# A change to a kernel

A Trainium2 kernel in Tile. Each change is traced through the code before it is run; then its result is given, and at the end why.

## The inputs

From the reference program:

~~~python
D_MODEL = 1024
BATCH = 1
SEQ = 256
DEPTH = 1
DEC_BATCH = 8
DEC_SEQ = 4
PAST_LEN = 1024
PAGE_SIZE = 128
D_PLE = 256
A_GROUPS = 4
A_WIDTH = 128
A_CHUNK = 128
A_DIM = A_GROUPS * A_WIDTH
B_HEADS = 8
B_HEAD_DIM = 64
B_DIM = B_HEADS * B_HEAD_DIM
MOBA_BLOCK = 256
MOBA_TOPK = 3
Q_BLOCK = 64
D_FF = 4 * D_MODEL
IN_DIM = 2 * A_DIM + 3 * B_DIM
EPS = 1e-6
kernel_name = "hymba_gmlp_moba_decode_step"
_drawn_inputs = setup_inputs
def setup_inputs(seed: int = 0) -> dict:
    key = jax.random.key(seed)
    ks = jax.random.split(key, 24)
    n_pages = PAST_LEN // PAGE_SIZE
    n_used = DEC_BATCH * n_pages
    n_pool = n_used + (n_used + 3) // 4
    f32 = jnp.float32
    nrm = lambda k, shp, sc: jax.random.normal(k, shp, f32) * sc
    gain = lambda k, shp: 1.0 + 0.05 * jax.random.normal(k, shp, f32)
    page_table = jax.random.permutation(ks[6], n_pool)[:n_used].reshape(DEC_BATCH, n_pages).astype(jnp.int32)
    return {
        "x_prompt": nrm(ks[0], (BATCH, SEQ, D_MODEL), 1.0),
        "x_sample": nrm(ks[1], (DEC_BATCH, DEC_SEQ, D_MODEL), 1.0),
        "p_prompt": nrm(ks[2], (DEPTH, BATCH, SEQ, D_PLE), 1.0),
        "p_sample": nrm(ks[3], (DEPTH, DEC_BATCH, DEC_SEQ, D_PLE), 1.0),
        "cache_k": nrm(ks[4], (DEPTH, n_pool, PAGE_SIZE, B_HEADS, B_HEAD_DIM), 1.0),
        "cache_v": nrm(ks[5], (DEPTH, n_pool, PAGE_SIZE, B_HEADS, B_HEAD_DIM), 1.0),
        "page_table": page_table,
        "ln1": gain(ks[7], (DEPTH, D_MODEL)),
        "w_in": nrm(ks[8], (DEPTH, D_MODEL, IN_DIM), D_MODEL ** -0.5),
        "a_v_norm": gain(ks[9], (DEPTH, A_GROUPS, A_WIDTH)),
        "a_ws": nrm(ks[10], (DEPTH, A_GROUPS, A_CHUNK, A_CHUNK), A_CHUNK ** -0.5),
        "a_bs": gain(ks[11], (DEPTH, A_GROUPS, A_CHUNK)),
        "q_norm": gain(ks[12], (DEPTH, B_HEAD_DIM)),
        "k_norm": gain(ks[13], (DEPTH, B_HEAD_DIM)),
        "w_out": nrm(ks[14], (DEPTH, A_DIM + B_DIM, D_MODEL), (A_DIM + B_DIM) ** -0.5),
        "ln2": gain(ks[15], (DEPTH, D_MODEL)),
        "w_up": nrm(ks[16], (DEPTH, D_MODEL, D_FF), D_MODEL ** -0.5),
        "w_down": nrm(ks[17], (DEPTH, D_FF, D_MODEL), D_FF ** -0.5),
        "ln3": gain(ks[18], (DEPTH, D_MODEL)),
        "w_ple_gate": nrm(ks[19], (DEPTH, D_MODEL, D_MODEL), D_MODEL ** -0.5),
        "w_ple_proj": nrm(ks[20], (DEPTH, D_PLE, D_MODEL), D_PLE ** -0.5),
        "ple_norm": gain(ks[21], (DEPTH, D_MODEL)),
    }
def setup_inputs(seed=0):
    import zlib
    import numpy as np
    out = dict(_drawn_inputs(seed))
    spreads = {}
    factors = {'a_bs': 2.705, 'q_norm': 8.0, 'ln3': 8.0, 'ple_norm': 3.587}
    for name, (base, spread) in spreads.items():
        noise = np.random.default_rng([zlib.crc32(name.encode()), seed]).standard_normal(out[name].shape)
        drawn = base * np.exp(spread * noise) if base else spread * noise
        out[name] = __import__('jax').numpy.asarray(drawn.astype(out[name].dtype))
    for name, factor in factors.items():
        out[name] = (out[name] * factor).astype(out[name].dtype)
    return out
~~~

## The kernel

This version passes the check below.

~~~python
from contextlib import ExitStack
import concourse.bass as bass
import concourse.tile as tile
from concourse import mybir
from concourse._compat import with_exitstack
F32 = mybir.dt.float32
F32R = mybir.dt.float32r
I32 = mybir.dt.int32
AF = mybir.ActivationFunctionType
OP = mybir.AluOpType
AX = mybir.AxisListType
N = 288
NP = 256
NS = 32
D = 1024
EPS = 1e-6
SCALE = 0.125
NEG = -1e30
NRAW = 4
NHI = 3
NKV = 4
NTMP = 10
LEAD = 8.0
N_IN = 20
NPOOL = 80
POOL_PAGES = (1, 4, 7)
ORDER = (
    "q q m q q k k k K k v v K v v a K a a a K u u u V u G G V G G V "
    "A - V A - K K A - K A - K o V o V V V o o O O O O"
).split()
@with_exitstack
def tile_decode_step(ctx: ExitStack, tc: tile.TileContext, w, xT, pT, kT, vP, pt, vec, const, aws, abd, abs_,
                     y_o, k_o, v_o, s_o):
    nc = tc.nc
    ctx.enter_context(tc.manual_schedule())
    pe, act, dve, pool, sp = nc.tensor, nc.scalar, nc.vector, nc.gpsimd, nc.sync
    sb = ctx.enter_context(tc.tile_pool(name="sb", bufs=1))
    ps = ctx.enter_context(tc.tile_pool(name="ps", bufs=1, space=bass.MemoryType.PSUM))
    uid = [0]
    def stile(shape, tag, bufs=1, dt=F32):
        uid[0] += 1
        return sb.tile(shape, dt, name=f"{tag}_{uid[0]}", tag=tag, bufs=bufs)
    def ptile(tag, bufs):
        uid[0] += 1
        return ps.tile([128, 512], F32, name=f"{tag}_{uid[0]}", tag=tag, bufs=bufs)
    def mm_ps():
        return ptile("mm", 3)
    def misc_ps():
        return ptile("misc", 3)
    def s_ps():
        return ptile("S", 2)
    def tmp():
        return stile([128, N], "tmp", NTMP)
    pt_sb = stile([1, 64], "pt", dt=I32)
    vec_sb = stile([128, 38], "vec")
    cst = stile([128, 476], "const")
    aws_sb = stile([128, 4, 128], "aws")
    abd_sb = stile([NS, 4, NS], "abd")
    abs_sb = stile([128, 4, 128], "abs")
    ones = stile([128, 128], "ones")
    eps = stile([128, 1], "eps")
    pool.dma_start(pt_sb, pt)
    pool.dma_start(vec_sb, vec)
    dve.memset(ones, 1.0)
    dve.memset(eps, EPS)
    heps = stile([128, 1], "heps")
    dve.memset(heps, -0.5 * EPS)
    ln1 = lambda k: vec_sb[:, k:k + 1]
    ln2 = lambda k: vec_sb[:, 8 + k:9 + k]
    ln3 = lambda k: vec_sb[:, 16 + k:17 + k]
    plen = lambda k: vec_sb[:, 24 + k:25 + k]
    avn = lambda k: vec_sb[:, 32 + k:33 + k]
    qng = vec_sb[:, 36:37]
    kng = vec_sb[:, 37:38]
    ident = cst[:, 0:128]
    cmask = cst[:, 128:256]
    blk = cst[:, 256:384]
    omask = cst[:, 384:448]
    hmask = cst[:, 448:456]
    sel = cst[:, 456:472]
    iota = cst[:, 472:476]
    h = stile([128, 8, N], "h")
    e = stile([128, 8, N], "e")
    T1 = stile([128, 4 * N], "T1")
    Qbd = stile([128, 4 * N], "T6")
    pool.memset(Qbd, 0.0)
    Qb = Qbd[:, :1024].rearrange("p (j b q h) -> p j b q h", j=4, b=8, q=4, h=8)
    NW = w.shape[0]
    raw, hi, lo = {}, {}, {}
    def load_w(c, parts=1):
        if c >= NW:
            return
        raw[c] = stile([128, 1024], "raw", NRAW)
        n = 1024 // parts
        for i in range(parts):
            sp.dma_start(raw[c][:, n * i:n * i + n], w[c][:, n * i:n * i + n])
    def split_hi(c, a=0, b=1024):
        if c >= NW:
            return
        if a == 0:
            hi[c] = stile([128, 1024], "hi", NHI, F32R)
        act.activation(hi[c][:, a:b], raw[c][:, a:b], AF.Copy)
    def split_lo(c, a=0, b=1024):
        if c >= NW:
            return
        if a == 0:
            lo[c] = stile([128, 1024], "lo", NHI, F32R)
        dve.tensor_tensor(lo[c][:, a:b], raw[c][:, a:b], hi[c][:, a:b].bitcast(F32), OP.subtract)
    kvt = {}
    pace = {"pe": 0.0, "dma": 0.0, "page": 0, "used": 0}
    def load_pages(us, tile_needed=-1):
        pace["pe"] += us
        while pace["page"] < 128:
            t, i = divmod(pace["page"], 8)
            if t >= pace["used"] + NKV or (t > tile_needed and pace["dma"] >= pace["pe"] + LEAD):
                return
            if i == 0:
                kvt[t] = stile([128, 4096], "kv", NKV)
            g, kind, n = t // 8, (t // 4) % 2, t % 4
            b4, j = i // 2, i % 2
            eng = pool if i in POOL_PAGES else sp
            idx = (4 * g + b4) * 8 + 2 * n + j
            page = eng.value_load(pt_sb[0:1, idx:idx + 1], min_val=0, max_val=NPOOL - 1)
            src = (vP if kind else kT)[bass.ds(page, 1)].rearrange("o p f -> p (o f)")
            eng.dma_start(kvt[t][:, 512 * i:512 * (i + 1)], src)
            pace["page"] += 1
            pace["dma"] += 0.73
    pending = []
    def resume(gen):
        r = next(gen, None)
        if r is not None:
            pending.append([r, gen])
    def due(n):
        while True:
            q = next((q for q in pending if q[0] == n), None)
            if q is None:
                return
            pending.remove(q)
            resume(q[1])
    def step(unit=None, weights=None, us=2.95):
        if weights is not None:
            split_hi(weights + 2)
        for q in pending:
            q[0] = q[0] - 1 if q[0] else 0
            if q[0] == 0:
                q[0] = -1
        due(-1)
        if unit is not None:
            resume(unit)
        if weights is not None:
            split_lo(weights + 2)
            load_w(weights + 2 + NRAW)
            pace["dma"] += 1.46
        load_pages(us)
        due(0)
    def drain():
        while pending:
            step()
    def mm3(out, wh, wl, xh, xl, start, stop):
        pe.matmul(out, lhsT=wh, rhs=xh, start=start, stop=False)
        pe.matmul(out, lhsT=wh, rhs=xl, start=False, stop=False)
        pe.matmul(out, lhsT=wl, rhs=xh, start=False, stop=stop)
    def split(dh, dl, src, scale=None):
        if scale is None:
            act.activation(dh, src, AF.Copy)
            dve.tensor_tensor(dl, src, dh.bitcast(F32), OP.subtract)
        else:
            act.activation(dh, src, AF.Copy, scale=scale)
            dve.scalar_tensor_tensor(dl, src, scale, dh.bitcast(F32), OP.mult, OP.subtract)
    def stat(src, lhsT):
        p = misc_ps()
        pe.matmul(p[:, :N], lhsT=lhsT, rhs=src, start=True, stop=True)
        return p[:, :N]
    def rsqrt_act(ss, count):
        y, v, y2 = tmp(), tmp(), tmp()
        act.activation(y, ss, AF.Abs_reciprocal_sqrt, bias=eps, scale=1.0 / count)
        act.activation(v, ss, AF.Identity, bias=heps, scale=-0.5 / count)
        act.activation(y2, y, AF.Square)
        return y, v, y2
    def rsqrt_dve(r, y, v, y2):
        dve.tensor_tensor(v, v, y2, OP.mult)
        dve.scalar_tensor_tensor(r, v, 1.5, y, OP.add, OP.mult)
    def g_rstd(name, acc):
        t = rsqrt_act(stat(acc, ones), D)
        yield 0
        st[name] = stile([128, N], "rs", 2)
        rsqrt_dve(st[name], *t)
    st = {}
    def k8(c, A, B, p=None):
        p = mm_ps() if p is None else p
        for k in range(8):
            s = slice(128 * k, 128 * k + 128)
            mm3(p[:, :N], hi[c][:, s], lo[c][:, s], A[:, k], B[:, k], k == 0, k == 7)
        return p[:, :N]
    p_sb = stile([128, 2, N], "T5")
    sp.dma_start(p_sb, pT)
    load_w(0, 2)
    sp.dma_start(h[:, 0:4], xT[:, 0:4])
    load_w(1)
    sp.dma_start(h[:, 4:8], xT[:, 4:8])
    load_w(2, 2)
    load_w(3)
    pool.dma_start(cst, const)
    ph = T1[:, :2 * N].bitcast(F32R).rearrange("p (k n) -> p k n", k=2)
    pl = T1[:, 2 * N:].bitcast(F32R).rearrange("p (k n) -> p k n", k=2)
    split(ph, pl, p_sb)
    for i in range(2):
        split_hi(0, 512 * i, 512 * i + 512)
        split_lo(0, 512 * i, 512 * i + 512)
    load_w(4)
    Ah = stile([128, 8, N], "Ah", dt=F32R)
    Al = stile([128, 8, N], "Al", dt=F32R)
    sqx = [stile([128, 4, N], "T2"), stile([128, 4, N], "T3")]
    xacc = [tmp(), tmp()]
    def x_split(i):
        for k in range(4 * i, 4 * i + 4):
            split(Ah[:, k], Al[:, k], h[:, k], ln1(k))
    ep = []
    def u_p(c):
        for j in range(4):
            p = [mm_ps, mm_ps, s_ps, misc_ps][j]()
            ep.append(p)
            for k in range(2):
                s = slice(512 * k + 128 * j, 512 * k + 128 * j + 128)
                mm3(p[:, :N], hi[c][:, s], lo[c][:, s], ph[:, k], pl[:, k], k == 0, k == 1)
    def e_copy(a, b):
        for m in range(a, b):
            act.activation(e[:, m], ep[m][:, :N], AF.Copy)
    u_p(0)
    x_split(0)
    split_hi(1)
    split_lo(1)
    load_w(5)
    e_copy(0, 1)
    u_p(1)
    x_split(1)
    for i in range(2):
        split_hi(2, 512 * i, 512 * i + 512)
        split_lo(2, 512 * i, 512 * i + 512)
    load_w(6)
    e_copy(1, 4)
    split_hi(3)
    split_lo(3)
    load_w(7)
    e_copy(4, 8)
    def g_x():
        for i in range(2):
            act.activation(sqx[i], h[:, 4 * i:4 * i + 4], AF.Square)
        yield 0
        for i in range(2):
            dve.tensor_reduce(xacc[i], sqx[i].rearrange("p k n -> p n k"), AX.X, OP.add)
        dve.tensor_tensor(xacc[0], xacc[0], xacc[1], OP.add)
        yield 2
        yield from g_rstd("r1", xacc[0])
    resume(g_x())
    def g_embed():
        acc = stile([128, N], "eacc")
        act.activation(acc, e[:, 0], AF.Square)
        for m in range(1, 8):
            yield 1
            q = tmp()
            act.activation(q, e[:, m], AF.Square)
            dve.tensor_tensor(acc, acc, q, OP.add)
        yield 1
        t = rsqrt_act(stat(acc, ones), D)
        yield 0
        r = stile([128, N], "rs", 2)
        rsqrt_dve(r, *t)
        for m in range(8):
            yield 1
            dve.scalar_tensor_tensor(e[:, m], e[:, m], plen(m), r, OP.mult, OP.mult)
    def in_tile(c, name, tag):
        j = (c - 2) % 4
        if j == 0:
            st[name] = stile([128, 4, N], tag)
        return j, st[name][:, j]
    def u_qk(c, name, tag, g):
        p = k8(c, Ah, Al, s_ps() if c == 3 else None)
        yield {2: 3, 3: 2}.get(c, 1)
        j, dst = in_tile(c, name, tag)
        dve.tensor_tensor(dst, p, st["r1"], OP.mult)
        sq = tmp()
        act.activation(sq, dst, AF.Square)
        yield 2 if c in (4, 5) else 1
        t = rsqrt_act(stat(sq, blk), 64)
        yield 0
        r = tmp()
        rsqrt_dve(r, *t)
        dve.scalar_tensor_tensor(dst, dst, g, r, OP.mult, OP.mult)
        if name == "q":
            for hh in range(2):
                pp = slice(64 * hh, 64 * hh + 64)
                src = dst[pp, NP:N].rearrange("p (b q) -> p b q", b=8)
                if hh:
                    act.activation(Qb[pp, j, :, :, 2 * j + hh], src, AF.Copy)
                else:
                    dve.tensor_copy(Qb[pp, j, :, :, 2 * j + hh], src)
        elif j == 3:
            yield 2
            act.dma_start(k_o, st["k"])
    def nat(src, dst_p, dst_s):
        p = misc_ps()
        for c in range(2):
            pe.transpose(p[:, 128 * c:128 * c + 128], src[:, 128 * c:128 * c + 128], ident)
        pe.transpose(p[0:NS, 256:384], src[:, NP:N], ident)
        act.activation(dst_p, p[:, 0:256].rearrange("p (c f) -> p c f", c=2), AF.Copy)
        act.activation(dst_s, p[0:NS, 256:384], AF.Copy)
    vn_p = stile([128, 2, 512], "vnp")
    vn_s = stile([NS, 512], "vns")
    def u_v(c):
        p = k8(c, Ah, Al)
        yield 1
        j, dst = in_tile(c, "v", "T4")
        dve.tensor_tensor(dst, p, st["r1"], OP.mult)
        yield 1
        f = slice(128 * j, 128 * j + 128)
        nat(dst, vn_p[:, :, f], vn_s[:, f])
        if j == 3:
            act.dma_start(v_o, st["v"])
    def u_a(c):
        p = k8(c, Ah, Al)
        yield 1
        j, dst = in_tile(c, "a", "T5")
        dve.tensor_tensor(dst, p, st["r1"], OP.mult)
        act.activation(dst, dst, AF.Gelu_apprx_tanh)
        sq = stile([128, 384], "PP" if j < 2 else "PPT", 2)[:, :N]
        act.activation(sq, dst, AF.Square)
        st[f"sq{j}"] = sq
        if j < 3:
            return
        for j in range(4):
            if j % 2 == 0:
                yield 1
            t = rsqrt_act(stat(st[f"sq{j}"], ones), 128)
            r = tmp()
            rsqrt_dve(r, *t)
            dst = st["a"][:, j]
            dve.scalar_tensor_tensor(dst, dst, avn(j), r, OP.mult, OP.mult)
        for j in range(4):
            if j % 2 == 0:
                yield 1
            t = stile([128, 384], "PP" if j < 2 else "PPT", 2)
            st[f"an{j}"] = t
            nat(st["a"][:, j], t[:, :256].rearrange("p (c f) -> p c f", c=2), t[0:NS, 256:384])
        yield 1
        act.dma_start(s_o, st["a"][:, :, NP:N])
    def u_u(c):
        p = k8(c, Ah, Al)
        yield 1
        j, dst = in_tile(c, "u", "T1")
        dve.tensor_tensor(dst, p, st["r1"], OP.mult)
        act.activation(dst, dst, AF.Gelu_apprx_tanh)
    def mix():
        if "m" not in st:
            st["m"] = (stile([128, 8, N], "Ah", dt=F32R), stile([128, 8, N], "Al", dt=F32R))
        return st["m"]
    def u_g(g):
        an = st[f"an{g}"]
        p = misc_ps()
        for c in range(2):
            pe.matmul(p[:, 128 * c:128 * c + 128], lhsT=an[:, 128 * c:128 * c + 128], rhs=aws_sb[:, g, :],
                      start=True, stop=True)
        pe.matmul(p[:, NP:N], lhsT=an[0:NS, 256:384], rhs=abd_sb[:, g, :], start=True, stop=True)
        yield 1
        Mh, Ml = mix()
        t = tmp()
        dve.tensor_tensor(t[:, :NP].rearrange("p (c t) -> p c t", c=2), p[:, :NP].rearrange("p (c t) -> p c t", c=2),
                          abs_sb[:, g:g + 1, :].to_broadcast([128, 2, 128]), OP.add)
        dve.tensor_tensor(t[:, NP:].rearrange("p (b t) -> p b t", b=8), p[:, NP:N].rearrange("p (b t) -> p b t", b=8),
                          abs_sb[:, g:g + 1, 0:4].to_broadcast([128, 8, 4]), OP.add)
        dve.tensor_tensor(t, t, st["u"][:, g], OP.mult)
        act.activation(Mh[:, g], t, AF.Copy)
        yield 0
        dve.tensor_tensor(Ml[:, g], t, Mh[:, g].bitcast(F32), OP.subtract)
    def u_A(j):
        qn, kn = st["q"], st["k"]
        S = []
        for hh in range(2):
            pp = slice(64 * hh, 64 * hh + 64)
            p = misc_ps()
            S.append(p)
            tp = (64 * hh, 0)
            pe.matmul(p[:, 0:128], lhsT=qn[pp, j, 0:128], rhs=kn[pp, j, 0:128], start=True, stop=False,
                      tile_position=tp)
            pe.matmul(p[:, 0:128], lhsT=ident, rhs=cmask, start=False, stop=True)
            pe.matmul(p[:, 256:512], lhsT=qn[pp, j, 128:256], rhs=kn[pp, j, 0:256], start=True, stop=False,
                      tile_position=tp)
            pe.matmul(p[:, 384:512], lhsT=ident, rhs=cmask, start=False, stop=True)
        yield 1
        mx = stile([128, 4], "pmx", 2)
        sm = stile([128, 4], "psm", 2)
        P = [stile([128, 384], "PP", 2) for _ in range(2)]
        for hh in range(2):
            dve.tensor_reduce(mx[:, 2 * hh:2 * hh + 1], S[hh][:, 0:128], AX.X, OP.max)
            dve.tensor_reduce(mx[:, 2 * hh + 1:2 * hh + 2], S[hh][:, 256:512], AX.X, OP.max)
        dve.tensor_scalar(mx, mx, -SCALE, None, op0=OP.mult)
        for hh in range(2):
            act.activation(P[hh][:, 0:128], S[hh][:, 0:128], AF.Exp, bias=mx[:, 2 * hh:2 * hh + 1], scale=SCALE,
                           accum_out=sm[:, 2 * hh:2 * hh + 1])
            act.activation(P[hh][:, 128:384], S[hh][:, 256:512], AF.Exp, bias=mx[:, 2 * hh + 1:2 * hh + 2],
                           scale=SCALE, accum_out=sm[:, 2 * hh + 1:2 * hh + 2])
        yield 0
        dve.reciprocal(sm, sm)
        for hh in range(2):
            dve.tensor_scalar(P[hh][:, 0:128], P[hh][:, 0:128], sm[:, 2 * hh:2 * hh + 1], None, op0=OP.mult)
            dve.tensor_scalar(P[hh][:, 128:384], P[hh][:, 128:384], sm[:, 2 * hh + 1:2 * hh + 2], None, op0=OP.mult)
        yield 1
        PT = []
        for hh in range(2):
            p = misc_ps()
            for c in range(3):
                pe.transpose(p[:, 128 * c:128 * c + 128], P[hh][:, 128 * c:128 * c + 128], ident)
            PT.append(stile([128, 384], "PPT", 2))
            if hh:
                dve.tensor_copy(PT[hh], p[:, 0:384])
            else:
                act.activation(PT[hh], p[:, 0:384], AF.Copy)
        yield 1
        Mh, Ml = mix()
        p = misc_ps()
        for hh in range(2):
            f = slice(128 * j + 64 * hh, 128 * j + 64 * hh + 64)
            pp = slice(64 * hh, 64 * hh + 64)
            pe.matmul(p[pp, 0:256], lhsT=vn_p[:, 0, f], rhs=PT[hh][:, 0:256], start=True, stop=False,
                      tile_position=(0, 64 * hh))
            pe.matmul(p[pp, 128:256], lhsT=vn_p[:, 1, f], rhs=PT[hh][:, 256:384], start=False, stop=True,
                      tile_position=(0, 64 * hh))
        yield 1
        split(Mh[:, 4 + j, :NP], Ml[:, 4 + j, :NP], p[:, 0:256])
    def u_K(t):
        g, n = t // 8, t % 4
        kt = kvt[t].rearrange("p (b j c s) -> p b j c s", b=4, j=2, c=4)
        if n % 2 == 0:
            st[f"S{n // 2}"] = s_ps()
        S = st[f"S{n // 2}"]
        c0 = 256 * (n % 2)
        for j in range(4):
            for b in range(4):
                q0 = 256 * j + 128 * g + 32 * b
                pe.matmul(S[32 * b:32 * b + 32, c0:c0 + 256].rearrange("p (j s) -> p j s", j=2),
                          lhsT=Qbd[:, q0:q0 + 32], rhs=kt[:, b, :, j, :],
                          start=j == 0, stop=j == 3, tile_position=(0, 32 * b))
        if n == 3:
            po = misc_ps()
            for j in range(4):
                pe.matmul(po[:, 0:NS], lhsT=Qbd[:, 256 * j + 128 * g:256 * j + 128 * g + 128],
                          rhs=st["k"][:, j, NP:N], start=j == 0, stop=j == 3)
        pace["used"] += 1
        yield 1
        if n == 0:
            st["bs"] = stile([128, 4], "bs", 2)
            st["bm"] = stile([128, 5], "bm", 2)
            st["ow"] = stile([128, NS], "ow", 2)
        bs, bm, ow = st["bs"], st["bm"], st["ow"]
        dve.tensor_reduce(bs[:, n:n + 1], S[:, c0:c0 + 256], AX.X, OP.add)
        dve.tensor_reduce(bm[:, n:n + 1], S[:, c0:c0 + 256], AX.X, OP.max)
        if n < 3:
            return
        S0, S1 = st["S0"], st["S1"]
        dve.tensor_tensor(ow, po[:, 0:NS], omask[:, 32 * g:32 * g + 32], OP.add)
        dve.tensor_reduce(bm[:, 4:5], ow, AX.X, OP.max)
        P = stile([128, 4 * N], "T4")
        s1 = stile([128, 8], "s1", 2)
        w4 = stile([128, 4], "w4", 2)
        b5 = stile([128, 5], "b5", 2)
        dve.tensor_reduce(s1[:, 0:1], bs, AX.X, OP.min)
        dve.scalar_tensor_tensor(w4, bs, s1[:, 0:1], iota, OP.is_le, OP.mult)
        dve.tensor_reduce(s1[:, 1:2], w4, AX.X, OP.max)
        dve.tensor_scalar(b5[:, 0:4], w4, s1[:, 1:2], NEG, op0=OP.is_equal, op1=OP.mult)
        dve.memset(b5[:, 4:5], 0.0)
        dve.tensor_tensor(bm, bm, b5, OP.add)
        dve.tensor_reduce(s1[:, 2:3], bm, AX.X, OP.max)
        dve.tensor_scalar(b5, b5, s1[:, 2:3], SCALE, op0=OP.subtract, op1=OP.mult)
        sm = stile([128, 5], "sm", 2)
        for n in range(4):
            act.activation(P[:, 256 * n:256 * n + 256], (S0, S1)[n // 2][:, 256 * (n % 2):256 * (n % 2) + 256],
                           AF.Exp, bias=b5[:, n:n + 1], scale=SCALE, accum_out=sm[:, n:n + 1])
        act.activation(P[:, 1024:1056], ow, AF.Exp, bias=b5[:, 4:5], scale=SCALE, accum_out=sm[:, 4:5])
        yield 0
        rs = stile([128, 1], "rsum", 2)
        dve.tensor_reduce(rs, sm, AX.X, OP.add)
        dve.reciprocal(rs, rs)
        st[f"rs{g}"] = rs
        yield 1
        PT = stile([128, 4 * N], "PT")
        for i in range(2):
            p = misc_ps()
            for c in range(4):
                pe.transpose(p[:, 128 * c:128 * c + 128], P[:, 512 * i + 128 * c:512 * i + 128 * c + 128], ident)
            if i:
                dve.tensor_copy(PT[:, 512 * i:512 * i + 512], p)
            else:
                act.activation(PT[:, 512 * i:512 * i + 512], p, AF.Copy)
        p = misc_ps()
        pe.transpose(p[0:NS, 0:128], P[:, 1024:1056], ident)
        dve.tensor_copy(PT[0:NS, 1024:1152], p[0:NS, 0:128])
        st[f"PT{g}"] = PT
    def u_V(t):
        g, n = t // 8, t % 4
        PT, vt = st[f"PT{g}"], kvt[t]
        if n == 0:
            st["O"] = s_ps()
            for b in range(4):
                pe.matmul(st["O"][32 * b:32 * b + 32, :], lhsT=PT[0:NS, 1024 + 32 * b:1056 + 32 * b], rhs=vn_s,
                          start=True, stop=False, tile_position=(0, 32 * b))
        O = st["O"]
        for j in range(2):
            for b in range(4):
                c = 128 * (2 * n + j) + 32 * b
                v0 = 512 * (2 * b + j)
                pe.matmul(O[32 * b:32 * b + 32, :], lhsT=PT[:, c:c + 32], rhs=vt[:, v0:v0 + 512],
                          start=False, stop=n == 3 and j == 1, tile_position=(0, 32 * b))
        pace["used"] += 1
        if n < 3:
            return
        yield 1
        Om = stile([128, 4 * N], "T4")[:, :512]
        dve.scalar_tensor_tensor(Om.rearrange("p (h d) -> p h d", h=8), O.rearrange("p (h d) -> p h d", h=8),
                                 st[f"rs{g}"], hmask[:, :, None].to_broadcast([128, 8, 64]), OP.mult, OP.mult)
        yield 1
        Mh, Ml = mix()
        p = misc_ps()
        for j in range(4):
            pe.matmul(p[:, 16 * j:16 * j + 16], lhsT=Om[:, 128 * j:128 * j + 128], rhs=sel, start=True, stop=True)
        yield 1
        tk = slice(NP + 16 * g, NP + 16 * g + 16)
        split(Mh[:, 4:8, tk], Ml[:, 4:8, tk], p[:, 0:64].rearrange("p (j t) -> p j t", j=4))
    def u_out(c, half):
        Mh, Ml = mix()
        i = (c - 22) % 4
        P = []
        for jj in range(2):
            p = mm_ps()
            P.append(p)
            for k in range(4):
                s = slice(256 * k + 128 * jj, 256 * k + 128 * jj + 128)
                mm3(p[:, :N], hi[c][:, s], lo[c][:, s], Mh[:, 4 * half + k], Ml[:, 4 * half + k], k == 0, k == 3)
        yield 1
        for jj in range(2):
            m = 2 * i + jj
            dve.tensor_tensor(h[:, m], h[:, m], P[jj][:, :N], OP.add)
            if half:
                if jj == 0:
                    st[f"L{i}"] = stile([128, 4 * N], f"T{i + 1}")
                t = st[f"L{i}"].bitcast(F32R).rearrange("p (k s n) -> p k s n", k=2, s=2)
                residual(m, t[:, jj, 0], t[:, jj, 1], ln2(m), pool if 0 < m < 7 else dve)
    def residual(m, dh, dl, g, eng):
        split(dh, dl, h[:, m], g)
        if m == 0:
            st["acc"] = stile([128, N], "acc", 1)
            act.activation(st["acc"], h[:, m], AF.Square)
        else:
            q = tmp()
            act.activation(q, h[:, m], AF.Square)
            eng.tensor_tensor(st["acc"], st["acc"], q, OP.add)
    def mask_aws():
        pool.dma_start(aws_sb, aws)
        pool.dma_start(abd_sb, abd)
        pool.dma_start(abs_sb, abs_.partition_broadcast(128))
        pool.affine_select(out=aws_sb, in_=aws_sb, pattern=[[0, 4], [1, 128]], compare_op=OP.is_ge, fill=0.0, base=0,
                           channel_multiplier=-1)
        pool.affine_select(out=abd_sb, in_=abd_sb, pattern=[[0, 4], [1, NS]], compare_op=OP.is_ge, fill=0.0, base=0,
                           channel_multiplier=-1)
    wn, kn, cnt = 2, 0, {"g": 0, "A": 0}
    units = {
        "q": lambda c: u_qk(c, "q", "T2", qng), "k": lambda c: u_qk(c, "k", "T3", kng), "v": u_v, "a": u_a,
        "u": u_u, "o": lambda c: u_out(c, 0), "O": lambda c: u_out(c, 1),
    }
    for op in ORDER:
        if op in units:
            step(units[op](wn), wn)
            wn += 1
        elif op in "KV":
            load_pages(0, kn)
            step((u_K if op == "K" else u_V)(kn), us=2.1)
            kn += 1
        elif op in "GA":
            step((u_g if op == "G" else u_A)(cnt.setdefault(op, 0)), us=1.0 if op == "G" else 2.0)
            cnt[op] += 1
        elif op == "-":
            step(us=1.0)
        elif op == "m":
            mask_aws()
    hid = []
    for s in range(4):
        t = stile([128, 4096], "kv", NKV)
        hid += [t[:, 2 * N * i:2 * N * i + 2 * N] for i in range(7)]
    for nm in ("T5", "T6"):
        t = stile([128, 4 * N], nm)
        hid += [t[:, 2 * N * i:2 * N * i + 2 * N] for i in range(2)]
    hid = [t.bitcast(F32R).rearrange("p (s n) -> p s n", s=2) for t in hid]
    class Parts:
        def __init__(self, s):
            self.s = s
        def __getitem__(self, ix):
            k = ix[1]
            return st[f"L{k // 2}"].bitcast(F32R).rearrange("p (k s n) -> p k s n", k=2, s=2)[:, k % 2, self.s]
    def u_up(c, m):
        if m == 1:
            yield from ()
        p = k8(c, Parts(0), Parts(1))
        yield 2 if m == 0 else 1
        t, r = tmp(), tmp()
        dve.tensor_tensor(t, p, st["r2"], OP.mult)
        dve.scalar_tensor_tensor(r, t, 0.0, t, OP.max, OP.mult)
        act.activation(hid[m][:, 0], r, AF.Copy)
        yield 0
        dve.tensor_tensor(hid[m][:, 1], r, hid[m][:, 0].bitcast(F32), OP.subtract)
    def rstd_at(n, name):
        yield n
        yield from g_rstd(name, st["acc"])
    def u_dn(c, m, kg):
        if kg == 0:
            st["dp"] = mm_ps()
        p = st["dp"]
        for k in range(8):
            s = slice(128 * k, 128 * k + 128)
            x = hid[8 * kg + k]
            mm3(p[:, :N], hi[c][:, s], lo[c][:, s], x[:, 0], x[:, 1], kg == 0 and k == 0, kg == 3 and k == 7)
        if kg < 3:
            return
        yield 1
        dve.tensor_tensor(h[:, m], h[:, m], p[:, :N], OP.add)
        residual(m, Gh[:, m], Gl[:, m], ln3(m), dve)
    def u_gate(c, m):
        p = k8(c, Gh, Gl)
        yield 2 if m == 0 else 1
        t = tmp()
        dve.tensor_tensor(t, p, st["r3"], OP.mult)
        act.activation(t, t, AF.Sigmoid)
        dve.tensor_tensor(t, t, e[:, m], OP.mult)
        dve.tensor_tensor(h[:, m], t, h[:, m], OP.add)
        sp.dma_start(y_o[:, m], h[:, m])
    for m in range(32):
        if m == 1:
            resume(rstd_at(1, "r2"))
        step(u_up(wn, m), wn)
        wn += 1
    Gh = stile([128, 8, N], "Ah", dt=F32R)
    Gl = stile([128, 8, N], "Al", dt=F32R)
    for m in range(8):
        for kg in range(4):
            if (m, kg) == (0, 2):
                resume(g_embed())
            step(u_dn(wn, m, kg), wn)
            wn += 1
    for m in range(8):
        if m == 1:
            resume(rstd_at(1, "r3"))
        step(u_gate(wn, m), wn)
        wn += 1
    drain()
def _constants():
    import numpy as np
    c = np.zeros((128, 476), np.float32)
    i = np.arange(128)
    c[:, 0:128] = np.eye(128)
    c[:, 128:256] = np.where(i[None, :] <= i[:, None], 0.0, NEG)
    c[:, 256:384] = (i[:, None] // 64 == i[None, :] // 64)
    b4, q = i // 32, (i % 32) // 8
    for g in range(2):
        key = np.arange(32)
        ok = (key[None, :] // 4 == (4 * g + b4)[:, None]) & (key[None, :] % 4 <= q[:, None])
        c[:, 384 + 32 * g:416 + 32 * g] = np.where(ok, 0.0, NEG)
    c[:, 448:456] = (i[:, None] % 8 == np.arange(8)[None, :])
    c[:, 456:472] = (i[:, None] // 8 == np.arange(16)[None, :])
    c[:, 472:476] = np.arange(1, 5)[None, :]
    return c
def kernel(x_prompt, x_sample, p_prompt, p_sample, cache_k, cache_v, page_table,
           ln1, w_in, a_v_norm, a_ws, a_bs, q_norm, k_norm, w_out,
           ln2, w_up, w_down, ln3, w_ple_gate, w_ple_proj, ple_norm):
    import numpy as np
    import concourse.bacc as _bacc
    from concourse.bass_utils import run_bass_kernel_spmd as _run
    A = lambda a: np.asarray(a)
    x = np.concatenate([A(x_prompt).reshape(NP, D), A(x_sample).reshape(NS, D)])
    p = np.concatenate([A(p_prompt).reshape(NP, 256), A(p_sample).reshape(NS, 256)])
    feat = lambda a: a.T.reshape(-1, 128, N).transpose(1, 0, 2)
    def chunks(m, kt, nf):
        a = A(m)
        a = a.reshape(a.shape[0] // (128 * kt), kt, 128, a.shape[1] // nf, nf)
        return a.transpose(3, 0, 2, 1, 4).reshape(-1, 128, 1024)
    wi = A(w_in)[0]
    cols = [wi[:, s:s + 512] for s in (1024, 1536, 2048, 512, 0)]
    wo = A(w_out)[0]
    wall = np.concatenate(
        [chunks(A(w_ple_proj)[0], 2, 512)] + [chunks(c, 8, 128) for c in cols]
        + [chunks(wo[:512], 4, 256), chunks(wo[512:], 4, 256), chunks(A(w_up)[0], 8, 128),
           chunks(A(w_down)[0], 8, 128), chunks(A(w_ple_gate)[0], 8, 128)])
    kc = A(cache_k)[0].reshape(NPOOL, 128, 4, 2, 64).transpose(0, 3, 4, 2, 1).reshape(NPOOL, 128, 512)
    vc = A(cache_v)[0].reshape(NPOOL, 128, 512)
    c8 = lambda a: A(a).reshape(-1, 128).T
    vec = np.concatenate([c8(ln1), c8(ln2), c8(ln3), c8(ple_norm), A(a_v_norm)[0].T,
                          np.tile(A(q_norm)[0], 2)[:, None], np.tile(A(k_norm)[0], 2)[:, None]], axis=1)
    ws = A(a_ws)[0]
    aws = ws.transpose(2, 0, 1)
    abd = np.zeros((8, 4, 4, 8, 4), np.float32)
    for b in range(8):
        abd[b, :, :, b, :] = ws[:, :4, :4].transpose(2, 0, 1)
    ins = {
        "w": wall, "xT": feat(x), "pT": feat(p), "kT": kc, "vP": vc,
        "pt": A(page_table).reshape(1, 64), "vec": vec, "const": _constants(),
        "aws": aws, "abd": abd.reshape(NS, 4, NS), "abs": A(a_bs)[0],
    }
    ins = {k: np.ascontiguousarray(v) for k, v in ins.items()}
    outs = {"y_o": (128, 8, N), "k_o": (128, 4, N), "v_o": (128, 4, N), "s_o": (128, 4, NS)}
    nc = _bacc.Bacc("TRN2", target_bir_lowering=False, num_devices=1)
    args = [nc.dram_tensor(k, v.shape, mybir.dt.from_np(v.dtype), kind="ExternalInput").ap() for k, v in ins.items()]
    args += [nc.dram_tensor(k, s, F32, kind="ExternalOutput").ap() for k, s in outs.items()]
    with tile.TileContext(nc) as tc:
        tile_decode_step(tc, *args)
    r = _run(nc, [ins], core_ids=[0]).results[0]
    tok = lambda a: np.ascontiguousarray(np.asarray(a).transpose(2, 1, 0).reshape(a.shape[2], -1))
    y, k, v, s = (tok(r[n]) for n in outs)
    return (y[:NP].reshape(1, NP, D), y[NP:].reshape(8, 4, D),
            k[:NP].reshape(1, 1, NP, 8, 64), v[:NP].reshape(1, 1, NP, 8, 64),
            k[NP:].reshape(1, 8, 4, 8, 64), v[NP:].reshape(1, 8, 4, 8, 64),
            s.reshape(1, 8, 4, 4, 128))
~~~

## The check

Each version is built for the chip and then run in the instruction-level simulator with its race detector on. The run must end, and the outputs must be finite and agree with the reference within bounds. A version can fail by a data race, a semaphore race, a deadlock, NaN or inf, wrong values, a read of memory that it has not written, or a refusal by the build. The simulator fills memory that was never written with NaN and refuses most reads of bytes that still belong to an earlier tile. Tile gives a tile its slot at its first write; tiles of one tag take their slots in the order in which the code first writes them, while other ready work may be reordered; a deadlock over slots is found when the kernel is built.

## Change 1, to the kernel above

~~~diff
--- before.py
+++ after.py
@@ -25,8 +25,8 @@
 NPOOL = 80
 POOL_PAGES = (1, 4, 7)
 ORDER = (
-    "q q m q q k k k K k v v K v v a K a a a K u u u V u G G V G G V "
-    "A - V A - K K A - K A - K o V o V V V o o O O O O"
+    "q q m q q k k k K k v K v v K v K u u u V u a V a a V a V - - - G G K G G K "
+    "A K A K A A - V o V o V o V o - - O O O O"
 ).split()
 @with_exitstack
 def tile_decode_step(ctx: ExitStack, tc: tile.TileContext, w, xT, pT, kT, vP, pt, vec, const, aws, abd, abs_,
@@ -328,14 +328,15 @@
         st[f"sq{j}"] = sq
         if j < 3:
             return
-        for j in range(4):
-            if j % 2 == 0:
-                yield 1
-            t = rsqrt_act(stat(st[f"sq{j}"], ones), 128)
-            r = tmp()
-            rsqrt_dve(r, *t)
-            dst = st["a"][:, j]
-            dve.scalar_tensor_tensor(dst, dst, avn(j), r, OP.mult, OP.mult)
+        for i in range(2):
+            yield 1
+            ts = [rsqrt_act(stat(st[f"sq{j}"], ones), 128) for j in (2 * i, 2 * i + 1)]
+            yield 0
+            for j in (2 * i, 2 * i + 1):
+                r = tmp()
+                rsqrt_dve(r, *ts[j % 2])
+                dst = st["a"][:, j]
+                dve.scalar_tensor_tensor(dst, dst, avn(j), r, OP.mult, OP.mult)
         for j in range(4):
             if j % 2 == 0:
                 yield 1
@@ -389,7 +390,11 @@
         yield 1
         mx = stile([128, 4], "pmx", 2)
         sm = stile([128, 4], "psm", 2)
-        P = [stile([128, 384], "PP", 2) for _ in range(2)]
+        if j % 2:
+            t = stile([128, 4 * N], "T5")
+            P = [t[:, 0:384], t[:, 384:768]]
+        else:
+            P = [stile([128, 384], "PP", 2) for _ in range(2)]
         for hh in range(2):
             dve.tensor_reduce(mx[:, 2 * hh:2 * hh + 1], S[hh][:, 0:128], AX.X, OP.max)
             dve.tensor_reduce(mx[:, 2 * hh + 1:2 * hh + 2], S[hh][:, 256:512], AX.X, OP.max)
@@ -405,12 +410,15 @@
             dve.tensor_scalar(P[hh][:, 0:128], P[hh][:, 0:128], sm[:, 2 * hh:2 * hh + 1], None, op0=OP.mult)
             dve.tensor_scalar(P[hh][:, 128:384], P[hh][:, 128:384], sm[:, 2 * hh + 1:2 * hh + 2], None, op0=OP.mult)
         yield 1
-        PT = []
+        if j % 2:
+            t = stile([128, 4 * N], "T1")
+            PT = [t[:, 0:384], t[:, 384:768]]
+        else:
+            PT = [stile([128, 384], "PPT", 2) for _ in range(2)]
         for hh in range(2):
             p = misc_ps()
             for c in range(3):
                 pe.transpose(p[:, 128 * c:128 * c + 128], P[hh][:, 128 * c:128 * c + 128], ident)
-            PT.append(stile([128, 384], "PPT", 2))
             if hh:
                 dve.tensor_copy(PT[hh], p[:, 0:384])
             else:
@@ -481,7 +489,7 @@
         dve.tensor_reduce(rs, sm, AX.X, OP.add)
         dve.reciprocal(rs, rs)
         st[f"rs{g}"] = rs
-        yield 1
+        yield 2
         PT = stile([128, 4 * N], "PT")
         for i in range(2):
             p = misc_ps()
@@ -681,7 +689,7 @@
         a = a.reshape(a.shape[0] // (128 * kt), kt, 128, a.shape[1] // nf, nf)
         return a.transpose(3, 0, 2, 1, 4).reshape(-1, 128, 1024)
     wi = A(w_in)[0]
-    cols = [wi[:, s:s + 512] for s in (1024, 1536, 2048, 512, 0)]
+    cols = [wi[:, s:s + 512] for s in (1024, 1536, 2048, 0, 512)]
     wo = A(w_out)[0]
     wall = np.concatenate(
         [chunks(A(w_ple_proj)[0], 2, 512)] + [chunks(c, 8, 128) for c in cols]
~~~

### Trace

1. Hunks in order.
 - `ORDER`: moves u before a, spreads K/V, and interleaves A with K. It touches misc(3), S(2), mm(3), kv(4), T1, T4, T5, PP and PPT.
 - `u_a`: statistics are taken in pairs, using misc and tmp(10).
 - `u_A`, P: odd j takes T5.
 - `u_A`, PT: odd j takes T1, otherwise PPT.
 - `u_K`: `yield 2` before PT.
 - `cols`: host order becomes u, then a.

2. Weight indices. `wn` starts at 2. Four q use 2..5, k 6..9, v 10..13, u 14..17, a 18..21, o 22..25 and O 26..29. `cols` is now 1024, 1536, 2048, 0, 512. Columns 0 (u) therefore meet chunks 14..17, and columns 512 (a) meet 18..21. `(c - 2) % 4` is 0 at both 14 and 18. The host and device orders match.

3. K/V order. The letters give K0..K3, V4..V7, K8..K11, V12..V15, as `kind = (t // 4) % 2` requires. The prefix through k9 is unchanged, so K0 sees the same Qbd writes. K3 reads all four `st["k"]` slices, written well before it.

4. Does V4 meet a missing `PT0` after `yield 2`? K3 runs at step s. Softmax is at s+1 (u14), and `rs` is at the end of s+1 by `due(0)`. The count drops to 1 at u15 and resumes at u16, where `st[f"PT{g}"] = PT` is set. V4 is the next step. For g=1, K11 is followed by A2 (softmax), A3 (count 1), `-` (PT), then V12. The names exist in time.

5. Tag T4. v13's second continuation is at u14, where `nat` and `act.dma_start(v_o, st["v"])` run. It stands before K3's softmax in `pending`, so P follows v's last reader. PT0's transposes of P are at u16. Om for g=0 comes one step after V7. The second P follows K11 and is transposed at `-`. The second Om follows V15. Each tile's readers are emitted before its successor's first write.

6. Number V7 as step 0. Then `-` is 1..3, G0=4, G1=5, K8=6, G2=7, G3=8, K9=9, A0=10, K10=11, A1=12, K11=13, A2=14, A3=15, `-`=16, V12=17, o=18, V13=19, V15=23, `-`=25..26, O=27..30. a21 is at -1. Its gelu and squares are at 0, statistic pairs at 1 and 2, `nat` at 3 and 4, and `s_o` at 5. G0 at 4 reads an0 written at 3. G2 at 7 reads an2 written at 4.

7. Paired statistics. `ts` holds six tmp tiles until `yield 0`, then two r tiles are written. Ten slots serve these with no u or q chains open. Each misc tile is read by `rsqrt_act` before the next statistic. `ts[j % 2]` picks index 0 for even j and 1 for odd j, which is correct.

8. T5 and T1. `st["a"]` is last read at 5 by the s_o DMA. A1's P is first written at 13 and read by transposes at 14. A3's P is written at 16. `st["u"]` is last read one step after G3, at 9. A1's PT is written at 14 and read at 15, and A3's PT is written at 17 and read at 18. L0 in T1 begins at 28. Slices 0:384 and 384:768 lie inside 1152 columns and are wholly written before reading. These reuses are ordered.

9. Mixed tile. V7's split into `Mh[:, 4:8, tk]` is at 3, after a21's matmuls read the old Ah/Al at -1. For g=1 the split is at 26 and O26 starts at 27. A3's split is at 19. G3's low part is written at 9, before o22 at 18. All feed values exist under the right names.

10. S tag. S0', S1' and O' start at 6, 11 and 17. O is last read at 1, and S0'/S1' are last read by exp at 14. Two slots suffice.

11. misc, three slots, around K11.
 - At 13, A0's PV tile is written, A1's exp reads its two score tiles, and `po` takes a freed slot.
 - At 14, pending is A0, K11, A1: A0's PV and po are read, A1's transposes are copied at once, and A2 takes two.
 - At 15, A1 writes a PV tile, A2's exp frees two, and A3 takes two. Three are held.
 - Pending then reads K11, A1, A3, A2.

12. Is step 16 a cycle? K11 is first and writes a fourth misc tile by `pe.transpose`. The oldest, A1's PV, is read only by `split(Mh[:, 4 + j, :NP], ...)`, emitted after K11's `act.activation(PT[...], p, AF.Copy)`. If ScalarE kept code order, the copy would wait for the transpose, the transpose for the slot, and the slot for the split behind the copy. The true dependences do not close: the split needs only A1's PV matmuls, already issued, and Mh, already owned. The stated rule lets ready work be reordered around a blocked first write, so the split can go first and free the slot. What `manual_schedule()` restricts is not printed. This stays the main risk.

13. The rest of 16 and 17. A1's split and A3's exp free all earlier tiles. A2's transposes, its PV and A3's transposes then fit in three slots.

14. PSUM hardware rules. The skill's PSUM page says a `first_mm` matmul clears bits over its bank and quadrants. Each new transpose or statistic group has its own misc bank. The matmul forms inside A and V are unaltered, and no accumulating group is interleaved with another in one bank and quadrant. The new T1/T5 operands are SBUF fp32 at full partition starts, legal for TensorE, VectorE and ScalarE.

15. Weighing. Indices, names, values and single-slot reuses close. The riskiest access is K11's transpose into a fourth misc tile at step 16, which A1's ready split releases if it may move ahead. A strict engine order would make that a build-time slot deadlock. On the stated scheduling rule a pass is the likelier forecast, with deadlock the alternative.

Verdict before the run: it passes the check (chance of passing: 60 in 100).

### Result

The version deadlocked.

~~~text
DeadlockException: Deadlock detected!
Tile raw_325_2809 (needed by I-2810, InstDMACopy from kernel.py::96) is waiting for a slot of tag 'raw' of pool 'sb' (bufs=4); all of that tag's slots are held by raw_200_1663, raw_206_1747, raw_212_1803, raw_217_1896.
Tile misc_305_2647 (needed by I-2648, InstMatmult from kernel.py::497) is waiting for a slot of tag 'misc' of pool 'ps' (bufs=3); all of that tag's slots are held by misc_297_2593, misc_302_2611, misc_303_2616.
If the tiles on a line above must be live at the same time, raise bufs= for their tag or give some of them another tag.
  line 718, in kernel: with tile.TileContext(nc) as tc:
~~~

## Trying a fix

Step 12 found it: `misc_305_2647` is K11's first `PT` transpose; `misc_297_2593` is A1's PV tile, `misc_302_2611` and `misc_303_2616` A3's scores. `manual_schedule()` keeps ScalarE order. The `raw` wait likely follows. K11 must transpose before A3 starts; moving `-` preserves `yield 2`.

~~~diff
--- before.py
+++ after.py
@@ -27,5 +27,5 @@
 ORDER = (
     "q q m q q k k k K k v K v v K v K u u u V u a V a a V a V - - - G G K G G K "
-    "A K A K A A - V o V o V o V o - - O O O O"
+    "A K A K A - A V o V o V o V o - - O O O O"
 ).split()
 @with_exitstack
~~~

At step 16 only A1's PV tile is held, so K11's three transposes rotate through two slots. A1's split and A2's copies then free slots for A3. At 17 A2's PV and A3's scores total three; A3's split moves to 20, before O26 at 27. `PT1` still precedes V12. The remaining risk is a later slot wait or race that the deadlock hid; the recount shows none. Chance of passing: 88 in 100.

The patched version passed the check.

The patched version passed; it was not run on a chip. The patch cures the fault for the check. It gives up the gap between A3 and V12: A3 now starts at step 16. Two phrases need correction. "K11's three transposes": it issues nine, into three misc tiles. "K11 must transpose before A3 starts": emitting those transposes after A1's split and A3's exps, as `yield 3` would, is another place to mend.

## Why change 1 failed

Under `manual_schedule()` each engine keeps code order, so a first write into a full tag deadlocks when the reads that would free its slot stand, in their engine's order, behind work that waits for that write. The printed `ctx.enter_context(tc.manual_schedule())` and the message point to this rule. VectorE has the same shape as ScalarE here: `dve.tensor_copy(PT[...], p)` stands before the subtraction in A1's split and the `tensor_reduce` reads of A3's scores.

Before the change, K11 resumed for `PT` after `yield 1`, and no A unit followed K11. The last A stood two steps ahead of it, with a `-` between, so its score tiles had been read before those transposes.

On a chip. The build stops while the instructions are being ordered, so no program exists and nothing reaches a chip.

The trace in hindsight. Step 12 built the exact cycle, with the right step, the right fourth tile and the right blocked split, then set it aside: "The stated rule lets ready work be reordered around a blocked first write, so the split can go first". That assumed that the general allowance still applied inside one engine's stream. The printed `ctx.enter_context(tc.manual_schedule())`, with a hand-built `pending` queue that fixes emission order, was evidence against it.

Step 13 rests on step 12 and is false for this build: A1's split and A3's exps never free their tiles. Step 15 ranked the cycle as the alternative when it was the outcome. Step 11's recount holds, and the message's uids confirm it. The patched version changes only where A3 starts, and its pass fits that count.

To carry over. When a change shifts a delayed continuation in a kernel under `manual_schedule()`, list the live tiles of each rotating tag in the order the continuations are emitted. For every first write into a full tag, check that the reads that free its slot do not stand, in their engine's code order, behind work that waits for that write. Emitting the write after those reads is the simple way to be sure.
